# A change to a kernel

A Trainium2 kernel in raw Bass. Each change is traced through the code before it is run; then its result is given, and at the end why.

## The inputs

From the reference program:

~~~python
D_MODEL = 1024
BATCH = 1
SEQ = 1024
DEPTH = 2
N_HEADS_A = 8
HEAD_DIM_A = 64
ROPE_DIM_A = HEAD_DIM_A // 4
DILATED_BRANCHES = ((128, 1), (512, 4), (2048, 16))
MLA_HEADS = 8
MLA_NOPE = 64
MLA_ROPE = 32
MLA_V = 64
MLA_Q_RANK = 256
MLA_KV_RANK = 128
ROPE_THETA = 500000.0
Q_BLOCK = 128
MIX_A = N_HEADS_A * HEAD_DIM_A
MIX_B = MLA_HEADS * MLA_V
ATTN_IN = 3 * MIX_A + MLA_Q_RANK + MLA_KV_RANK + MLA_ROPE
D_INNER = 2 * D_MODEL
SSD_HEADDIM = 64
SSD_HEADS = D_INNER // SSD_HEADDIM
SSD_GROUPS = 4
D_STATE = 128
D_CONV = 4
CHUNK = 256
XBC_DIM = D_INNER + 2 * SSD_GROUPS * D_STATE
SSD_IN = D_INNER + XBC_DIM + SSD_HEADS
N_GROUPS = 4
EXPERTS_PER_GROUP = 8
N_EXPERTS = N_GROUPS * EXPERTS_PER_GROUP
TOP_K_IN_GROUP = 2
D_EXPERT = 512
MOE_BLOCK = 128
NORM_EPS = 1e-6
kernel_name = 'hybrid_dilated_mla_ssd_hmoe'
~~~

The reference program's inputs, by name, type and shape:

~~~text
x: float32 [1, 1024, 1024]
positions: int32 [1, 1024]
attn_norm: float32 [1, 1024]
w_in_attn: float32 [1, 1024, 1952]
mla_q_norm: float32 [1, 256]
w_uq: float32 [1, 256, 768]
mla_kv_norm: float32 [1, 128]
w_ukv: float32 [1, 128, 1024]
w_out_attn: float32 [1, 1024, 1024]
ssd_norm: float32 [1, 1024]
w_in_ssd: float32 [1, 1024, 5152]
conv_w: float32 [1, 4, 3072]
conv_b: float32 [1, 3072]
dt_bias: float32 [1, 32]
a_log: float32 [1, 32]
d_skip: float32 [1, 32]
gate_norm: float32 [1, 2048]
w_out_ssd: float32 [1, 2048, 1024]
moe_norm: float32 [2, 1024]
w_group: float32 [2, 1024, 4]
b_group: float32 [2, 4]
w_router: float32 [2, 1024, 32]
b_router: float32 [2, 32]
w_gate: float32 [2, 32, 1024, 512]
w_up: float32 [2, 32, 1024, 512]
w_down: float32 [2, 32, 512, 1024]
final_norm: float32 [1024]
~~~

## The kernel

This version passes the check below. Parts that the changes do not touch are left out, as marked.

~~~python
import math
from contextlib import ExitStack
import numpy as np
import concourse.bass as bass
from concourse import mybir
F32 = mybir.dt.float32
I32 = mybir.dt.int32
F32R = mybir.dt.float32r
ALU = mybir.AluOpType
ACT = mybir.ActivationFunctionType
AX = mybir.AxisListType
P = 128
D = 1024
S = 1024
NT = S // P
# ... lines 16 to 34 left out
NBLK = NE + 2 * S // P
# ... lines 36 to 51 left out
C_ID = 0
C_FREQ = C_ID + P
C_EARLY = C_FREQ + NFREQ
C_MASKA = C_EARLY
C_MASKB = C_MASKA + S
C_UPPER = C_MASKB + S
C_STRICT = C_UPPER + P
C_ONES = C_STRICT + P
C_IOTA = C_ONES + P
C_TOK = C_IOTA + P
C_DESC = C_TOK + 2 * NT
C_GDESC = C_DESC + EPG
C_BLK = C_GDESC + NG
NC_ = C_BLK + (NBLK - NE)
def constants():
    c = np.zeros((P, NC_), np.float32)
    c[:, C_ID:C_ID + P] = np.eye(P)
    q = np.arange(P)[:, None]
    dist = q + (S - P) - np.arange(S)[None, :]
    many = sum(((dist >= 0) & (dist <= w) & (dist % d == 0)).astype(np.float64) for w, d in BRANCHES)
    c[:, C_MASKA:C_MASKA + S] = np.where(many > 0, -np.log(np.maximum(many, 1)), -NEG)
    c[:, C_MASKB:C_MASKB + S] = np.where(dist >= 0, 0.0, -NEG)
    i = np.arange(P)[None, :]
    c[:, C_UPPER:C_UPPER + P] = q <= i
    c[:, C_STRICT:C_STRICT + P] = q < i
    c[:, C_ONES:C_ONES + P] = 1.0
    c[:, C_IOTA:C_IOTA + P] = i
    c[:, C_TOK:C_TOK + 2 * NT] = q + P * np.arange(2 * NT)[None, :] - NO_ROW
    def frequencies(rot):
        return (np.float32(THETA) ** (-np.arange(0, rot, 2, dtype=np.float32) / np.float32(rot))).astype(np.float32)
    c[:, C_FREQ:C_FREQ + NFREQ] = np.concatenate([s * frequencies(rot) for rot in (ROPE_A, ROPE_B) for s in (-1, 1)])
    c[:, C_DESC:C_DESC + EPG] = EPG - np.arange(EPG)
    c[:, C_GDESC:C_GDESC + NG] = NG - np.arange(NG)
    c[:, C_BLK:C_BLK + NBLK - NE] = np.arange(NBLK - NE)
    return c
PRIMED = 4
class Stage:
    spent = []
    def __init__(self, nc, name):
        self.nc, self.name, self.ctx, self.sems = nc, name, ExitStack(), []
    def __enter__(self):
        return self
    def sb(self, name, shape, dt=F32):
        return self.ctx.enter_context(self.nc.sbuf_tensor(f"{self.name}_{name}", shape, dt))
    def ps(self, name, shape, dt=F32):
        return self.ctx.enter_context(self.nc.psum_tensor(f"{self.name}_{name}", shape, dt))
    def sem(self, name):
        s = self.nc.alloc_semaphore(f"{self.name}_{name}")
        self.sems.append(s)
        return s
    def block(self, clear=True):
# ... lines 103 to 109 stand in the diff
            Stage.spent = Stage.spent + self.sems
class Names:
    pass
def bits(x):
    return x.bitcast(F32)
def split_product(nc, out, left, right, start, stop):
    (lh, ll), (rh, rl) = left, right
    nc.tensor.matmul(out, lh, rh, start=start, stop=False)
    nc.tensor.matmul(out, lh, rl, start=False, stop=False)
    return nc.tensor.matmul(out, ll, rh, start=False, stop=stop)
def keep_busy(nc, K, out, n):
    for _ in range(n):
        nc.tensor.transpose(out, K.ident, K.ident)
class Chain:
    def __init__(self, eng, sem, base=0):
        self.eng, self.sem, self.base, self.n = eng, sem, base, 0
    def __call__(self, ins):
        self.n += 1
        ins.then_inc(self.sem, 1)
        self.eng.wait_ge(self.sem, self.base + self.n)
LOW = QR + KVR + ROPE_B
BLOCKS = ((0, MIX_A), (MIX_A, MIX_A), (3 * MIX_A, LOW), (2 * MIX_A, MIX_A))
Q_BLK, K_BLK, L_BLK, V_BLK = range(4)
def project_stage(nc, K, A, F):
    UNITS = [(b, t) for b in range(len(BLOCKS)) for t in range(NT)]
    NU, NQK = len(UNITS), 2 * NT
    NW = ND * len(BLOCKS)
    RAW, RING, TOK, BANKS = 6, 9, 3, 3
    with Stage(nc, "proj") as st:
        HH, HL = (st.sb(n, [P, ND, S], F32R) for n in ("x_high", "x_low"))
        raw = [K.gain[:, j * HALF:(j + 1) * HALF] for j in range(2)] + [st.sb(f"raw{j}", [P, HALF]) for j in range(2, RAW)]
        wh, wl = ([st.sb(f"{n}{j}", [P, HALF], F32R) for j in range(RING)] for n in ("w_high", "w_low"))
        tok = [st.sb(f"tok{j}", [P, HA, DH]) for j in range(TOK)]
        cols = [st.sb(f"cols{a}", [P, HA // 2, P]) for a in range(2)]
        pos, posf = st.sb("pos", [NT, P], I32), st.sb("posf", [NT, P])
        ss, rstd = st.sb("ss", [P, NT]), st.sb("rstd", [P, NT])
        ss2, rstd2 = st.sb("ss2", [P, 2, NT]), st.sb("rstd2", [P, 2, NT])
        ta, tb = st.sb("rope_a", [P, HA, ROPE_A]), st.sb("rope_b", [P, HA, ROPE_A])
        kb = st.sb("rope_kb", [P, NT, ROPE_B])
        gains = st.sb("gain_rows", [2 * ND, P])
        junk2 = st.sb("junk2", [P, QR + KVR])
        ka = junk2[:, 0:NT * ROPE_B].rearrange("p (t n) -> p t n", n=ROPE_B)
        flat = F.low[:, :, :].rearrange("p t n -> p (t n)")
        junk, spare = flat[:, 2 * D:3 * D], st.sb("spare", [P, 1])
        ang, turns = (x[:, 0:NT * NFREQ].rearrange("p (t n) -> p t n", n=NFREQ) for x in (tok[1][:, :, :].rearrange("p h n -> p (h n)"), tok[2][:, :, :].rearrange("p h n -> p (h n)")))
        pm = [st.ps(f"pm{j}", [P, HALF]) for j in range(BANKS)]
        px = [st.ps(f"px{h}", [P, ND // 2, P]) for h in range(2)]
        pt = [st.ps(f"pt{a}", [P, HA // 2, P]) for a in range(2)]
        pp = st.ps("pp", [P, 4, P])
        consts_in, vecs_in, pos_in, rest_in, gains_out = (st.sem(n) for n in ("consts_in", "vecs_in", "pos_in", "rest_in", "gains_out"))
        x_loaded = [st.sem(f"x_loaded{t}") for t in range(NT)]
        raw_loaded = [st.sem(f"raw_loaded{j}") for j in range(RAW)]
        stored = [st.sem(f"stored{a}") for a in range(2)]
        pos_cast, pos_turned, angle, sine, gains_turned, gains_kept = (st.sem(n) for n in (
            "pos_cast", "pos_turned", "angle", "sine", "gains_turned", "gains_kept"))
        one, squares, mean, root, inverse, x_turned, x_high, x_low = (st.sem(n) for n in (
            "one", "squares", "mean", "root", "inverse", "x_turned", "x_high_ready", "x_low_ready"))
# ... lines 167 to 196 left out
        def _(sp):
# ... lines 198 to 205 left out
            def store(i):
# ... lines 207 to 209 left out
                sp.dma_start(dst[:, :, tile(t)], cols[i % 2][:, :, :]).then_inc(stored[i % 2], 16)
# ... lines 211 to 236 left out
            for a in range(2):
                sp.wait_ge(stored[a], 16 * (NQK // 2))
# ... lines 239 to 289 left out
        def _(act):
# ... lines 291 to 300 left out
            def take_root(t):
                act.wait_ge(mean, t + 1)
                nc.scalar.activation(rstd[:, t:t + 1], ss[:, t:t + 1], ACT.Sqrt).then_inc(root, 1)
# ... lines 304 to 327 left out
            nc.scalar.activation(spare[:, :], spare[:, :], ACT.Sqrt)
# ... lines 329 to 353 left out
        def _(dve):
# ... lines 355 to 360 left out
            def square(t):
# ... lines 362 to 366 left out
                V.tensor_scalar(ss[:, t:t + 1], ss[:, t:t + 1], 1.0 / D, EPS, ALU.mult, ALU.add).then_inc(mean, 1)
            def invert(t):
                dve.wait_ge(root, t + 1)
# ... lines 370 to 409 left out
            def keep(i):
                dve.wait_ge(turned, i + 1)
                if i >= 2:
                    dve.wait_ge(stored[i % 2], 16 * (i // 2))
# ... lines 414 to 442 left out
            V.memset(spare[:, :], 1.0).then_inc(one, 1)
# ... lines 444 to 617 left out
def attention_stage(nc, K, early_dma):
    PAIRS = (HA + HB) // 2
    STEPS = [(p, t) for p in range(PAIRS) for t in range(NT)]
    NS, RING, BANKS, EARLY = len(STEPS), 4, 2, HALF // P
    with Stage(nc, "att") as st:
        qk = [st.sb(f"qk{a}", [P, 4, S]) for a in range(2)]
        pr = [st.sb(f"pr{n}", [P, S]) for n in range(RING)]
# ... lines 625 to 627 left out
        sc = [st.ps(f"sc{a}", [P, S]) for a in range(2)]
# ... lines 629 to 737 left out
        def _(dve):
            def mask(s, a):
# ... lines 740 to 747 left out
                nc.vector.tensor_tensor_reduce(pr[n % RING][:, 0:w], sc[a][:, 0:w], m[:, S - w:S], 1.0, -NEG, ALU.add, ALU.min,
# ... lines 749 to 811 left out
def out_stage(nc, K, A):
    with Stage(nc, "out") as st:
        wh, wl = (st.sb(n, [P, ND, D], F32R) for n in ("w_high", "w_low"))
        oh, ol = ([st.sb(f"{n}{a}", [P, ND, P], F32R) for a in range(2)] for n in ("o_high", "o_low"))
        py = [st.ps(f"py{a}", [P, D]) for a in range(2)]
        junk, spare = st.sb("junk", [P, D]), st.sb("spare", [P, 1])
# ... lines 818 to 821 left out
        mean, root, rstd_ok = (st.sem(n) for n in ("mean", "root", "rstd_ready"))
# ... lines 823 to 848 left out
        def _(act):
# ... lines 850 to 858 left out
            nc.scalar.activation(spare[:, :], K.ones[:, 0:1], ACT.Sqrt)
# ... lines 860 to 866 left out
            act.wait_ge(mean, 1)
            nc.scalar.activation(K.rstd[:, 0:NT - 1], K.rstd[:, 0:NT - 1], ACT.Sqrt).then_inc(root, 1)
            square(NT - 1)
        @block.vector
        def _(dve):
# ... lines 872 to 882 left out
            for t in range(NT):
# ... lines 884 to 888 left out
                if t == NT - 2:
                    dve.wait_ge(squares, NT - 1)
                    V.tensor_scalar(K.rstd[:, 0:NT - 1], K.ssq[:, 0:NT - 1], 1.0 / D, EPS, ALU.mult, ALU.add).then_inc(mean, 1)
                    dve.wait_ge(root, 1)
                    V.reciprocal(K.rstd[:, 0:NT - 1], K.rstd[:, 0:NT - 1]).then_inc(rstd_ok, 1)
                    dve.wait_ge(rstd_ok, 1)
# ... lines 895 to 899 left out
def attention_layer(nc, K, A):
    with Stage(nc, "attn_layer") as outer:
        ctx, K.wo_loaded = outer.ctx, outer.sem("wo_loaded")
        def sb(name, shape):
            return ctx.enter_context(nc.sbuf_tensor(name, shape, F32))
        K.first, K.first_in = [K.gain[:, n * HALF:(n + 1) * HALF] for n in range(2)], outer.sem("first_in")
        K.kr_stored = outer.sem("shared_stored")
        K.q_stored, K.k_stored = ([outer.sem(f"{n}_stored{a}") for a in range(2)] for n in "qk")
        with ExitStack() as early:
            def tmp(name, shape, dt=F32):
                return early.enter_context(nc.sbuf_tensor(name, shape, dt))
# ... lines 911 to 916 left out
        K.B2, K.B1 = (sb(n, [P, ND, S]) for n in ("B2", "B1"))
        K.B3 = K.X
# ... lines 919 to 924 left out
def ssd_project_stage(nc, K, A):
# ... lines 926 to 928 left out
    NTILES, RAW, PAR, BANKS, RING = len(TILES), 3, range(2), 4, 3
# ... lines 930 to 952 left out
    with Stage(nc, "sproj") as st:
        raw = [K.gain[:, :], st.sb("raw1", [P, D]), K.pre[:, 4 * S + 2 * (LEFT + S):5 * S + 2 * (LEFT + S)]]
        with ExitStack() as early:
            hn = [early.enter_context(nc.sbuf_tensor(f"sproj_hn{a}", [P, D], F32))[:, :] for a in PAR]
# ... lines 957 to 961 left out
        acc, c, u = ([K.pre[:, first + a * w:first + (a + 1) * w] for a in PAR] for first, w in ((0, S), (2 * S, S), (4 * S, LEFT + S)))
        both = st.sb("z", [P, 2, GW])
# ... lines 964 to 968 left out
        ss, rstd, spare = st.sb("ss", [P, NT]), st.sb("rstd", [P, NT]), st.sb("spare", [P, 1])
# ... lines 970 to 985 left out
        squares, mean, root, inverted, scaled, x_turned, x_high, x_low, gained = (st.sem(n) for n in (
            "squares", "mean", "root", "inverted", "scaled", "x_turned", "x_high", "x_low", "gained"))
# ... lines 988 to 1011 left out
        def _(sp):
# ... lines 1013 to 1016 left out
            def rows_of(t):
                for k in PAR:
                    if t >= RING:
                        sp.wait_ge(added[k], t - RING + 1)
                    r = k * S + t * P
# ... lines 1022 to 1119 left out
        def _(act):
# ... lines 1121 to 1161 left out
            def take_root(t):
                act.wait_ge(mean, t + 1)
                nc.scalar.activation(ss[:, t:t + 1], ss[:, t:t + 1], ACT.Sqrt).then_inc(root, 1)
# ... lines 1165 to 1172 left out
            nc.scalar.activation(spare[:, :], K.ones[:, 0:1], ACT.Sqrt)
# ... lines 1174 to 1242 left out
        def _(dve):
# ... lines 1244 to 1265 left out
            def convolve(i):
# ... lines 1267 to 1272 left out
                V.tensor_scalar(acc[a][:, :], u[a][:, 0:S], tap[:, t, 0:1], None, ALU.mult).then_inc(steps, 1)
                for n in range(1, CONV):
                    dve.wait_ge(steps, (CONV - 1) * i + n)
                    last = V.scalar_tensor_tensor(out=acc[a][:, :], in0=u[a][:, n:n + S], scalar=tap[:, t, n:n + 1], in1=acc[a][:, :],
# ... lines 1277 to 1319 left out
            def average(t):
                dve.wait_ge(squares, t + 1)
                V.tensor_scalar(ss[:, t:t + 1], ss[:, t:t + 1], 1.0 / D, EPS, ALU.mult, ALU.add).then_inc(mean, 1)
            def invert(t):
                dve.wait_ge(root, t + 1)
# ... lines 1325 to 1391 left out
def scan_stage(nc, K, A, early_dma):
    GW, KT = HG * HD, HG * HD // P
    ITEMS = [(g, c) for g in range(G) for c in range(NT)]
    NI, RING, LOAD = len(ITEMS), 4, 4
    with Stage(nc, "scan") as st:
# ... lines 1397 to 1408 left out
        px, py = ([st.ps(f"{n}{a}", [P, GW]) for a in PAR] for n in ("px", "py"))
# ... lines 1410 to 1472 left out
        def _(pe):
# ... lines 1474 to 1487 left out
            def back(n):
# ... lines 1489 to 1513 left out
            for n in range(NI):
                if n + 1 < NI:
                    front(n + 1)
                back(n)
# ... lines 1518 to 1558 left out
        def _(dve):
# ... lines 1560 to 1580 left out
            def back(n):
# ... lines 1582 to 1604 left out
            for n in range(NI):
                if n + 1 < NI:
                    front(n + 1)
                back(n)
# ... lines 1609 to 1638 left out
def ssd_out_stage(nc, K, A):
# ... lines 1640 to 1642 left out
    with Stage(nc, "sout") as st:
# ... lines 1644 to 1648 left out
        py = [st.ps(f"py{a}", [P, D]) for a in range(2)]
        junk = st.sb("junk", [P, D])
        mean, root, rstd_ok, scaled, turned, high_ok, low_ok, w_high, w_low, done, added, squares, gain_in = (st.sem(n) for n in (
            "mean", "root", "rstd_ready", "scaled", "turned", "high_ready", "low_ready", "w_high_ready", "w_low_ready",
# ... lines 1653 to 1667 left out
        def _(act):
# ... lines 1669 to 1674 left out
            act.wait_ge(mean, 1)
            nc.scalar.activation(K.ss[:, :, :], K.ss[:, :, :], ACT.Sqrt).then_inc(root, 1)
# ... lines 1677 to 1695 left out
            act.wait_ge(mean, 2)
            nc.scalar.activation(K.rstd[:, 0:NT - 1], K.rstd[:, 0:NT - 1], ACT.Sqrt).then_inc(root, 1)
            square(ITEMS - 1)
        @block.vector
        def _(dve):
# ... lines 1701 to 1712 left out
            V.tensor_scalar(K.ss[:, :, :], K.ss[:, :, :], 1.0 / (DI // G), EPS, ALU.mult, ALU.add).then_inc(mean, 1)
            dve.wait_ge(root, 1)
            V.reciprocal(K.ss[:, :, :], K.ss[:, :, :]).then_inc(rstd_ok, 1)
            dve.wait_ge(rstd_ok, 1)
# ... lines 1717 to 1737 left out
            V.tensor_scalar(K.rstd[:, 0:NT - 1], K.ssq[:, 0:NT - 1], 1.0 / D, EPS, ALU.mult, ALU.add).then_inc(mean, 1)
            dve.wait_ge(root, 2)
            V.reciprocal(K.rstd[:, 0:NT - 1], K.rstd[:, 0:NT - 1]).then_inc(rstd_ok, 1)
            dve.wait_ge(rstd_ok, 2)
# ... lines 1742 to 1778 left out
def ssd_layer(nc, K, A):
    with Stage(nc, "ssd_layer") as outer:
        ctx, K.wo_loaded = outer.ctx, outer.sem("wo_loaded")
        def sb(name, shape):
            return ctx.enter_context(nc.sbuf_tensor(name, shape, F32))
        K.heads, K.ss = sb("heads", [P, 7, NT, HS]), sb("gate_ss", [P, NT, G])
        W = HG * HALF
        X = HG * HD // P * HALF
        K.pre = sb("pre", [P, W + X + 2 * (HALF + CONV - 1)])
        K.sums = K.pre[:, 0:W].rearrange("p (h n) -> p h n", n=HALF)
        K.xT = K.pre[:, W:W + X].rearrange("p (k n) -> p k n", n=HALF)
        K.bT, K.cT = (K.pre[:, W + X + n * HALF:W + X + (n + 1) * HALF] for n in range(2))
        K.first_loaded, K.first_sums = outer.sem("first_loaded"), outer.sem("first_sums")
        def first_operands(sp):
            sp.dma_start(K.bT, K.XC[DI // P, :, 0:HALF]).then_inc(K.first_loaded, 16)
            sp.dma_start(K.cT, K.XC[DI // P + G, :, 0:HALF]).then_inc(K.first_loaded, 16)
            sp.dma_start(K.xT, K.XC[0:HG * HD // P, :, 0:HALF].rearrange("k p n -> p k n")).then_inc(K.first_loaded, 16)
            sp.dma_start(K.sums, K.CSR[0:HG, 0:HALF].partition_broadcast(P)).then_inc(K.first_sums, 16)
        K.first_operands = first_operands
        with ExitStack() as early:
            K.HH, K.HL = (early.enter_context(nc.sbuf_tensor(f"ssd_{n}", [P, ND, S], F32R)) for n in ("high", "low"))
            ssd_project_stage(nc, K, A)
        K.w_out = sb("w_out", [P, DI // P // 2, D])
        K.y_first = [sb(f"y_first{a}", [P, G // 2, DI // G]) for a in range(2)]
        K.y_loaded = [outer.sem(f"y_loaded{a}") for a in range(2)]
        def out_weights(sp, k):
            if k < DI // P // 2:
                sp.dma_start(K.w_out[:, k, :], A["w_out_ssd"][k * P:(k + 1) * P, :]).then_inc(K.wo_loaded, 16)
        scan_stage(nc, K, A, out_weights)
        ssd_out_stage(nc, K, A)
def plan_stage(nc, K, A, layer, M, first_weights):
    C, T2, RING, CH = K.consts, 2 * NT, 4, 2 * P
    PACK = 4096
    HALVES = P // 2 + NL
    with Stage(nc, f"plan{layer}") as st:
        wr = st.sb("wr", [P, ND, NL])
        rstd = K.rstd
        gf = K.gain
        hn = K.hn_first + [st.sb(f"hn{a}", [P, D])[:, :] for a in range(2, RING)]
        hT = [st.sb(f"hT{a}", [P, ND, CH]) for a in range(2)]
        lt, fold = st.sb("lt", [HALVES, S]), st.sb("fold", [HALVES, NL])
        L = st.sb("L", [P, NT, NL])
        gm, gv, m1, m2, ex, den, gden = (st.sb(n, [P, NT]) for n in ("gm", "gv", "m1", "m2", "ex", "den", "gden"))
        eden = [st.sb(f"eden{k}", [P, NT]) for k in range(2)]
        goh, gt = st.sb("goh", [P, NT, NG]), st.sb("gt", [P, NT, NG])
        pick = st.sb("pick", [P, NT, EPG, NG])
        ing, et = st.sb("ing", [P, NT, EPG]), st.sb("et", [P, NT, EPG])
        oh = [st.sb(f"oh{k}", [P, NT, EPG]) for k in range(2)]
        either = st.sb("either", [P, NT, EPG])
        choice = st.sb("choice", [P, 2, NT, NE])
        both = st.sb("both", [P, NT, NE])
        before = st.sb("before", [P, NT, NE])
        cum = st.sb("cum", [P, NT, NE])
        prod = st.sb("prod", [P, 2, NT, NE])
        count, more, diag = (st.sb(n, [P, NE]) for n in ("count", "more", "diag"))
        mine = st.sb("mine", [P, 1])
        rank, extra, where, expert, start, first = (st.sb(n, [P, T2]) for n in ("rank", "extra", "where", "expert", "start", "first"))
        planf = st.sb("planf", [P, 1 + NE])
        row1, col1 = st.sb("row1", [P, T2, P]), st.sb("col1", [P, T2, NBLK])
        second = st.sb("second", [P, NBLK])
        tp = [st.ps(f"tp{a}", [P, ND, P]) for a in range(2)]
        lg = [st.ps(f"lg{a}", [P, HALF]) for a in range(2)]
# ... lines 1841 to 1848 stand in the diff
            "chain", "exp_in", "exp_done", "chosen", "counted", "mine_ready", "firsts", "one_hot", "placed", "cleared"))
        stored = [st.sem(f"stored{a}") for a in range(RING)]
        block = st.block()
        @block.sync
        def _(sp):
            for j in range(2):
                sp.dma_start(wr[:, j * (ND // 2):(j + 1) * (ND // 2), :],
                             A["w_route"][layer].rearrange("(k p j) n -> j p k n", p=P, j=2)[j]).then_inc(wr_loaded, 16)
            for s in M.primed:
                sp.sem_inc(s, PRIMED)
            for t in range(NT):
                if t >= 2:
                    sp.wait_ge(rows, t - 1)
                sp.dma_start(K.HN[t * P:(t + 1) * P, :], hn[t % RING]).then_inc(stored[t % RING], 16)
            first_weights(sp)
            for a in range(RING):
                sp.wait_ge(stored[a], 16 * (NT // RING))
# ... lines 1866 to 1875 stand in the diff
                if t >= 2:
                    pe.wait_ge(rows, t - 1)
                    pe.wait_ge(kept, t - 1)
                for j in range(ND):
                    last = nc.tensor.transpose(tp[t % 2][:, j, :], hn[t % RING][:, j * P:(j + 1) * P], K.ident)
                last.then_inc(turned, 1)
            def logits_of(j):
                pe.wait_ge(kept, 2 * j + 2)
                if j >= 2:
                    pe.wait_ge(lt_ok, j - 1)
                for k in range(ND):
                    first = k % 2 * P // 2
                    last = nc.tensor.matmul(lg[j % 2][first:first + NL, 0:CH], wr[:, k, :], hT[j % 2][:, k, :], start=(k < 2), stop=(k >= ND - 2))
                last.then_inc(by_expert, 1)
            def keep_busy(n):
                for _ in range(n):
                    nc.tensor.matmul(tp[0][:, 0:4, :], K.ident, C[:, C_UPPER:C_UPPER + HALF], start=True, stop=True)
            def turn_back(j):
                pe.wait_ge(lt_ok, j + 1)
                for t in (2 * j, 2 * j + 1):
                    last = nc.tensor.matmul(plogits[:, t, :], lt[:, t * P:(t + 1) * P], fold[:, :], start=True, stop=True)
                last.then_inc(logits, 1)
            turn(0)
            turn(1)
            pe.wait_ge(wr_loaded, 32)
            pe.wait_ge(fold_ok, 1)
            for j in range(NT // 2):
                if j + 1 < NT // 2:
                    turn(2 * j + 2)
                    turn(2 * j + 3)
                logits_of(j)
                if j:
                    turn_back(j - 1)
            turn_back(NT // 2 - 1)
            keep_busy(6)
            pe.wait_ge(chosen, 1)
            nc.tensor.matmul(pcum[:, 1, :, :], K.ones, both[:, :, :], start=True, stop=True)
            nc.tensor.matmul(pcum[:, 0, :, :], K.strict, both[:, :, :], start=True, stop=True).then_inc(counted, 1)
            keep_busy(2)
            pe.wait_ge(mine_ok, 1)
            nc.tensor.matmul(pfirst, mine[:, 0:1].to_broadcast([P, P]), K.strict[:, 0:NE], start=True, stop=True).then_inc(firsts, 1)
            keep_busy(8)
            for n in range(T2):
                if n % NT == 0:
                    pe.wait_ge(onehot, n // NT + 1)
                last = nc.tensor.matmul(ptab, row1[:, n, :], col1[:, n, :], start=(n == 0), stop=(n == T2 - 1))
            last.then_inc(placed, 1)
        @block.scalar
        def _(act):
            act.wait_ge(mean, 1)
            nc.scalar.activation(rstd[:, NT - 1:], rstd[:, NT - 1:], ACT.Sqrt).then_inc(root, 1)
            def keep_logits(j):
                act.wait_ge(by_expert, j + 1)
                act.wait_ge(lt_clear, 1)
# ... lines 1930 to 1946 left out
        def _(dve):
            step = Chain(dve, chain)
            V = nc.vector
            def over(x, shape, axis):
                return x.unsqueeze(axis).to_broadcast(shape)
# ... lines 1952 to 1964 left out
            V.tensor_scalar(rstd[:, NT - 1:], K.ssq[:, NT - 1:], 1.0 / D, EPS, ALU.mult, ALU.add).then_inc(mean, 1)
            V.tensor_tensor(fold[:, :], K.ident[0:HALVES, 0:NL], K.ident[0:HALVES, P // 2:P // 2 + NL], ALU.add).then_inc(fold_ok, 1)
            for t in range(2, NT):
                if t == NT - 1:
                    dve.wait_ge(root, 1)
                    V.reciprocal(rstd[:, t:], rstd[:, t:]).then_inc(rstd_ok, 1)
                    dve.wait_ge(rstd_ok, 1)
                if t >= RING:
                    dve.wait_ge(turned, t - RING + 1)
                    dve.wait_ge(stored[t % RING], 16 * (t // RING))
# ... lines 1975 to 1991 left out
            V.tensor_tensor(both[:, :, :].rearrange("p t (g e) -> p t g e", g=NG), *chosen_of(either), ALU.mult).then_inc(chosen, 1)
            V.tensor_tensor(ex[:, :], m2[:, :], m1[:, :], ALU.subtract).then_inc(expin, 1)
            for k in range(2):
                step(V.tensor_tensor(choice[:, k, :, :].rearrange("p t (g e) -> p t g e", g=NG), *chosen_of(oh[k]), ALU.mult))
            for k in range(2):
                step(V.scalar_tensor_tensor(out=expert[:, k * NT:(k + 1) * NT], in0=gden[:, :], scalar=-float(EPG), in1=eden[k][:, :],
                                            op0=ALU.mult, op1=ALU.subtract))
            step(V.tensor_scalar(expert[:, :], expert[:, :], float(NG * EPG + EPG), None, ALU.add))
            dve.wait_ge(counted, 1)
            step(V.tensor_reduce(count[:, :], pcum[:, 1, :, :].rearrange("p t e -> p e t"), AX.X, ALU.add))
            step(V.tensor_scalar(more[:, :], count[:, :], -1.0, 0.0, ALU.add, ALU.max))
            whole(more[:, :], more[:, :], P)
            V.tensor_tensor_reduce(diag[:, :], more[:, :], K.ident[:, 0:NE], 1.0, 0.0, ALU.mult, ALU.add, mine[:, :]).then_inc(mine_ok, 1)
            step(V.memset(before[:, 0, :], 0.0))
            for t in range(NT - 1):
                step(V.tensor_tensor(before[:, t + 1, :], before[:, t, :], pcum[:, 1, t, :], ALU.add))
            step(V.tensor_tensor(cum[:, :, :], before[:, :, :], pcum[:, 0, :, :], ALU.add))
            dve.wait_ge(firsts, 1)
            step(V.scalar_tensor_tensor(out=cum[:, :, :], in0=over(pfirst, [P, NT, NE], 1), scalar=float(PACK), in1=cum[:, :, :],
                                        op0=ALU.mult, op1=ALU.add))
            for k in range(2):
                step(V.tensor_tensor(prod[:, k, :, :], choice[:, k, :, :], cum[:, :, :], ALU.mult))
            step(V.tensor_reduce(rank[:, :], prod[:, :, :, :].rearrange("p k t e -> p (k t) e"), AX.X, ALU.add))
            for part, unit in ((first, PACK), (extra, P)):
                whole(part[:, :], rank[:, :], unit)
                step(V.scalar_tensor_tensor(out=rank[:, :], in0=part[:, :], scalar=-float(unit), in1=rank[:, :], op0=ALU.mult, op1=ALU.add))
            step(V.tensor_tensor(start[:, :], first[:, :], extra[:, :], ALU.add))
            step(V.scalar_tensor_tensor(out=start[:, :], in0=start[:, :], scalar=float(NE - 1), in1=expert[:, :], op0=ALU.add, op1=ALU.subtract))
            step(V.tensor_scalar(extra[:, :], extra[:, :], 0.0, None, ALU.is_gt))
            step(V.tensor_tensor(start[:, :], start[:, :], extra[:, :], ALU.mult))
            step(V.tensor_tensor(where[:, :], expert[:, :], start[:, :], ALU.add))
            for h in range(2):
                part = slice(h * NT, (h + 1) * NT)
                shape = [P, NT, NBLK]
                V.tensor_tensor(row1[:, part, :], over(C[:, C_IOTA:C_IOTA + P], [P, NT, P], 1), over(rank[:, part], [P, NT, P], 2), ALU.is_equal)
                step(V.tensor_tensor(col1[:, part, :], over(C[:, C_IOTA:C_IOTA + NBLK], shape, 1), over(where[:, part], shape, 2), ALU.is_equal))
                V.tensor_tensor(col1[:, part, :], col1[:, part, :], over(C[:, C_TOK + h * NT:C_TOK + (h + 1) * NT], shape, 2),
                                ALU.mult).then_inc(onehot, 1)
            dve.wait_ge(expd, 2)
            step(V.tensor_reduce(gv[:, :], gt[:, :, :], AX.X, ALU.add))
            step(V.tensor_scalar(den[:, :], ex[:, :], 1.0, None, ALU.add))
            step(V.tensor_tensor(den[:, :], den[:, :], gv[:, :], ALU.mult))
            step(V.reciprocal(K.weight[:, 0, :], den[:, :]))
            step(V.tensor_tensor(K.weight[:, 1, :], K.weight[:, 0, :], ex[:, :], ALU.mult))
            step(V.memset(M.tokens[:, NBLK:], NO_ROW))
            step(V.tensor_tensor(M.upto[:, :], pfirst, more[:, :], ALU.add))
            step(V.tensor_copy(planf[:, 1:1 + NE], C[:, C_IOTA:C_IOTA + NE]))
            step(V.tensor_scalar(planf[:, 0:1], M.upto[:, NE - 1:NE], 1.0, None, ALU.add))
            whole(planf[:, 0:1], planf[:, 0:1], 2)
            step(V.tensor_scalar(planf[:, 0:1], planf[:, 0:1], float(NE // 2 - 1), None, ALU.add))
            step(V.tensor_copy(M.plan[:, 0:1 + NE], planf[:, :]))
# ... lines 2043 to 2049 stand in the diff
    FK = DE // P
    PIECES, AHEAD = 12, 3
    HALF_K = ND // 2
    with Stage(nc, f"moe{layer}") as st:
        wh, wl = ([st.sb(f"{n}{j}", [P, PIECE], F32R) for j in range(SPLIT_SLOTS)] for n in ("w_high", "w_low"))
        pick, back = ([st.sb(f"{n}{a}", [P, 1], I32) for a in range(2)] for n in ("pick", "back"))
        spare, unused = st.sb("spare", [P, 4], I32), st.sb("unused", [P, 4], I32)
        xg, gathered = M.xg, M.gathered
        xh, xl = ([st.sb(f"{n}{a}", [P, ND, P], F32R) for a in range(2)] for n in ("x_high", "x_low"))
        sg, hid = st.sb("sg", [P, DE]), st.sb("hid", [P, DE])
        owner = hid[:, :].rearrange("p (b e) -> p b e", e=NE)
        ownerf = sg[:, 0:NBLK - NE]
        hh, hl = ([st.sb(f"{n}{a}", [P, FK, P], F32R) for a in range(2)] for n in ("h_high", "h_low"))
        y = [st.sb(f"y{a}", [P, D]) for a in range(2)]
        pg, pu = st.ps("pg", [P, DE]), st.ps("pu", [P, DE])
        px, ph = st.ps("px", [P, FK, P]), st.ps("ph", [P, FK, P])
        py = [st.ps(f"py{a}", [P, D]) for a in range(2)]
        w_high, w_low, w_used, x_turned, x_high, x_low = M.w_high, M.w_low, M.w_used, M.x_turned, M.x_high, M.x_low
        h_turned, h_high, h_low, silu_done, hid_ok, y_kept = M.h_turned, M.h_high, M.h_low, M.silu_done, M.hid_ok, M.y_kept
        stored = [st.sem(f"stored{a}") for a in range(2)]
        picked, ready = M.picked, M.ready
        cleared, owners, planned = (st.sem(n) for n in ("cleared", "owners", "planned"))
        block = st.block(clear=False)
        def rounds_less_one(eng):
            return eng.value_load(M.plan[0:1, 0:1], min_val=NE // 2 - 1, max_val=NBLK // 2 - 1)
        def turned_first(a):
            return py[a][:, :].rearrange("p (k n) -> p k n", n=P)
        def ahead(i, c):
            return (i, c + AHEAD) if c + AHEAD < PIECES else (i + 1, c + AHEAD - PIECES)
        @block.sync
        def _(sp):
            n = rounds_less_one(sp)
            sp.wait_ge(planned, 1)
            def expert(b):
                return sp.value_load(M.plan[0:1, bass.ds(b + 1, 1)], min_val=0, max_val=NE - 1)
            def load(i, c, e):
                j = c % RAW_SLOTS
                sp.wait_ge(w_low, i * PIECES + (c - RAW_SLOTS + 1) + PRIMED)
                sp.dma_start(M.place(c), M.piece(c, e)).then_inc(M.raw_loaded[j], 16)
            with sp.Fori(0, n) as i:
                e = [expert(i * 2), expert(i * 2 + 1)]
                for c in range(RAW_SLOTS, PIECES):
                    load(i, c, e[BLOCK_OF[c]])
                e = [expert(i * 2 + 2), expert(i * 2 + 3)]
                for c in range(RAW_SLOTS):
                    load(i + 1, c, e[BLOCK_OF[c]])
            e = [expert(n * 2), expert(n * 2 + 1)]
            for c in range(RAW_SLOTS, PIECES):
                load(n, c, e[BLOCK_OF[c]])
            if layer:
                sp.dma_start(K.gain[:, :], A["final_norm"].partition_broadcast(P)).then_inc(K.final_in, 16)
            for a in range(2):
                sp.wait_ge(stored[a], n * 16 + 32)
            for k in range(2):
                sp.dma_start(K.y_rows[k], Y[k * S:k * S + P, :]).then_inc(K.y_in[k], 16)
        @block.gpsimd
        def _(pool):
            n = rounds_less_one(pool)
            def gather(b, a, done):
                nc.gpsimd.tensor_copy(pick[a][:, :], M.tokens[:, bass.ds(b, 1)]).then_inc(picked[a], 1)
                pool.wait_ge(picked[a], done + 1 + PRIMED)
                nc.gpsimd.tensor_tensor(spare[:, a:a + 1], pick[a][:, :], pick[a][:, :], ALU.add)
                nc.gpsimd.indirect_dma_start(out=xg[a][:, :], out_offset=None, in_=K.HN[:, :],
                                             in_offset=bass.IndirectOffsetOnAxis(ap=pick[a][:, :], axis=0),
                                             bounds_check=S - 1, oob_is_err=False).then_inc(gathered[a], 16)
            def scatter(i, a):
                pool.wait_ge(stored[a], i * 16 + 16)
                nc.gpsimd.tensor_copy(back[a][:, :], M.rows[:, bass.ds(i * 2 + a, 1)]).then_inc(ready[a], 1)
                pool.wait_ge(ready[a], i + 1 + PRIMED)
                pool.wait_ge(y_kept, i * 2 + a + 1 + PRIMED)
# ... lines 2120 to 2129 stand in the diff
                pool.dma_start(K.unused[a * P:(a + 1) * P, :], unused[:, :]).then_inc(stored[a], 16)
            for a in range(2):
                pool.wait_ge(gathered[a], 16)
                pool.wait_ge(x_turned, 2 * (a + 1) + PRIMED)
                gather(2 + a, a, 0)
            with pool.Fori(0, n) as i:
                for a in range(2):
                    pool.wait_ge(gathered[a], i * 16 + 32)
                    pool.wait_ge(x_turned, i * 4 + (4 + 2 * (a + 1)) + PRIMED)
                    gather(i * 2 + (4 + a), a, i + 1)
                for a in range(2):
                    scatter(i, a)
            for a in range(2):
                scatter(n, a)
                pool.wait_ge(gathered[a], n * 16 + 32)
            pool.nop()
        @block.tensor
        def _(pe):
            n = rounds_less_one(pe)
            def turn_x(i, a, half):
                seq = 2 * a + half
                pe.wait_ge(gathered[a], i * 16 + 16)
                pe.wait_ge(x_low, i * 4 + seq + PRIMED)
                for j in range(FK):
                    c = (half * FK + j) * P
                    last = nc.tensor.transpose(px[:, j, :], xg[a][:, c:c + P], K.ident)
                last.then_inc(x_turned, 1)
            def first(i, c, a, out, half):
                j = c % SPLIT_SLOTS
                h, l = (w[j][:, :].rearrange("p (k n) -> p k n", n=DE) for w in (wh, wl))
                pe.wait_ge(w_low, i * PIECES + c + 1 + PRIMED)
                for k in range(HALF_K):
                    kk = half * HALF_K + k
                    x = k % 2 * (ND // 2) + kk // 2
                    last = split_product(nc, out[:, :], (xh[a][:, x, :], xl[a][:, x, :]), (h[:, k, :], l[:, k, :]), kk == 0, kk == ND - 1)
                last.then_inc(w_used, 1)
            def down(i, c, a, half):
                j = c % SPLIT_SLOTS
                h, l = (w[j][:, :].rearrange("p (k n) -> p k n", n=D) for w in (wh, wl))
                pe.wait_ge(w_low, i * PIECES + c + 1 + PRIMED)
                for k in range(FK // 2):
                    kk = half * (FK // 2) + k
                    for cols in (slice(0, HALF), slice(HALF, D)):
                        last = split_product(nc, py[a][:, cols], (hh[a][:, kk, :], hl[a][:, kk, :]), (h[:, k, cols], l[:, k, cols]),
                                             kk == 0, kk == FK - 1)
                last.then_inc(w_used, 1)
            def turn_h(i, a):
                pe.wait_ge(hid_ok, i * 2 + a + 1 + PRIMED)
                pe.wait_ge(h_low, i * 2 + a + PRIMED)
                for j in range(FK):
                    last = nc.tensor.transpose(ph[:, j, :], hid[:, j * P:(j + 1) * P], K.ident)
                last.then_inc(h_turned, 1)
            def round_(i, more):
                pe.wait_ge(x_low, i * 4 + 2 + PRIMED)
                pe.wait_ge(silu_done, i * 2 + PRIMED)
                first(i, 0, 0, pg, 0)
                first(i, 1, 0, pg, 1)
                pe.wait_ge(hid_ok, i * 2 + PRIMED)
                first(i, 2, 0, pu, 0)
                first(i, 3, 0, pu, 1)
                if more:
                    turn_x(i + 1, 0, 0)
                pe.wait_ge(x_low, i * 4 + 4 + PRIMED)
                pe.wait_ge(silu_done, i * 2 + 1 + PRIMED)
                first(i, 4, 1, pg, 0)
                first(i, 5, 1, pg, 1)
                turn_h(i, 0)
                if more:
                    turn_x(i + 1, 0, 1)
                pe.wait_ge(hid_ok, i * 2 + 1 + PRIMED)
# ... lines 2200 to 2214 left out
            for a in range(2):
                pe.wait_ge(gathered[a], 16)
                for j in range(ND):
                    last = nc.tensor.transpose(turned_first(a)[:, j, :], xg[a][:, j * P:(j + 1) * P], K.ident)
# ... lines 2219 to 2223 left out
            for a in range(2):
                pe.wait_ge(stored[a], n * 16 + 32)
        @block.scalar
        def _(act):
# ... lines 2228 to 2245 left out
            def keep_y(i, a):
                act.wait_ge(w_used, i * PIECES + (2 * a + 10) + PRIMED)
                act.wait_ge(stored[a], i * 16 + 16)
# ... lines 2249 to 2288 left out
        def _(dve):
# ... lines 2290 to 2336 left out
            V.tensor_tensor(owner, M.upto[:, :].unsqueeze(1).to_broadcast(shape),
                            C[:, C_BLK:C_BLK + NBLK - NE].unsqueeze(2).to_broadcast(shape), ALU.is_le).then_inc(owners, 1)
            dve.wait_ge(owners, 1)
            V.tensor_reduce(ownerf, owner, AX.X, ALU.add).then_inc(owners, 1)
            dve.wait_ge(owners, 2)
            V.tensor_scalar(ownerf, ownerf, float(NE - 1), None, ALU.min).then_inc(owners, 1)
            dve.wait_ge(owners, 3)
            V.tensor_copy(M.plan[:, 1 + NE:], ownerf).then_inc(planned, 1)
# ... lines 2345 to 2352 left out
def combine_stage(nc, K, name, final=None):
    RING, OUT = 4, 4
    with Stage(nc, name) as st:
        rows = [[K.y_rows[k]] + [st.sb(f"rows{k}{a}", [P, D])[:, :] for a in range(1, RING)] for k in range(2)]
        junk, spare = st.sb("junk", [P, D]), st.sb("spare", [P, 1])
# ... lines 2358 to 2364 left out
        squares, mean, root, inverted, scaled, turned, kept, high_ok, lowered = (st.sem(n) for n in (
            "squares", "mean", "root", "inverted", "scaled", "turned", "kept", "high_ready", "lowered"))
        stored = [st.sem(f"stored{a}") for a in range(OUT)]
# ... lines 2368 to 2371 left out
        def _(sp):
            for t in range(1, NT):
                for k in range(2):
                    if t >= RING:
                        sp.wait_ge(added[k], t - RING + 1)
                    r = k * S + t * P
                    sp.dma_start(rows[k][t % RING], K.Y[r:r + P, :]).then_inc(got[k][t % RING], 16)
        @block.vector
        def _(dve):
# ... lines 2381 to 2390 left out
            def average(t):
                dve.wait_ge(squares, t + 1)
                V.tensor_scalar(ss[:, t:t + 1], ss[:, t:t + 1], 1.0 / D, EPS, ALU.mult, ALU.add).then_inc(mean, 1)
            def invert(t):
                dve.wait_ge(root, t + 1)
                V.reciprocal(rstd[:, t:t + 1], ss[:, t:t + 1]).then_inc(inverted, 1)
            def finish(t):
                if final is not None:
# ... lines 2399 to 2401 left out
                    if t >= OUT:
                        dve.wait_ge(stored[t % OUT], 16 * (t // OUT))
# ... lines 2404 to 2424 left out
        def _(act):
# ... lines 2426 to 2430 left out
            def take_root(t):
                act.wait_ge(mean, t + 1)
                nc.scalar.activation(ss[:, t:t + 1], ss[:, t:t + 1], ACT.Sqrt).then_inc(root, 1)
# ... lines 2434 to 2441 left out
            def store(t):
                for n, cols in enumerate(parts(t)):
                    act.wait_ge(scaled, t + 1 + n)
                    act.dma_start(K.out[t * P:(t + 1) * P, cols], hn[t % OUT][:, cols]).then_inc(stored[t % OUT], 16)
            nc.scalar.activation(spare[:, :], K.ones[:, 0:1], ACT.Sqrt)
# ... lines 2447 to 2459 left out
            if final is not None:
                for a in range(OUT):
                    act.wait_ge(stored[a], 16 * (NT // OUT + (a == OUT - 1)))
# ... lines 2463 to 2482 left out
def moe_layer(nc, K, A, layer):
    M = Names()
    with Stage(nc, f"moes{layer}") as st:
        M.raw = [st.sb(f"raw{j}", [P, PIECE]) for j in range(RAW_SLOTS)]
        M.raw_loaded = [st.sem(f"raw_loaded{j}") for j in range(RAW_SLOTS)]
        M.plan, M.upto = st.sb("plan", [P, 1 + NBLK], I32), st.sb("upto", [P, NE])
        M.tokens, M.rows = st.sb("tokens", [P, NBLK + 4], I32), st.sb("rows", [P, NBLK], I32)
        source = {kind: A[f"w_{kind}"][layer].rearrange("e (k p j) n -> e p k (j n)", p=P, j=2) for kind in ("gate", "up")}
        source['down'] = A["w_down"][layer].rearrange("e (k p) n -> e p k n", p=P)
        def piece(c, e):
            w = source[KIND_OF[c]]
            k = w.shape[2] // 2
            return w[bass.ds(e, 1), :, c % 2 * k:(c % 2 + 1) * k, :].rearrange("a p k n -> p (a k) n")
        def place(c):
            return M.raw[c % RAW_SLOTS][:, :].rearrange("p (k n) -> p k n", n=D)
        M.piece, M.place = piece, place
# ... lines 2499 to 2501 left out
        M.xg = [st.sb(f"xg{a}", [P, D]) for a in range(2)]
        M.gathered = [st.sem(f"gathered{a}") for a in range(2)]
        M.w_high, M.w_low, M.w_used = (st.sem(n) for n in ("w_high_ready", "w_low_ready", "w_used"))
        M.x_turned, M.x_high, M.x_low = (st.sem(n) for n in ("x_turned", "x_high_ready", "x_low_ready"))
        M.h_turned, M.h_high, M.h_low = (st.sem(n) for n in ("h_turned", "h_high_ready", "h_low_ready"))
        M.silu_done, M.hid_ok, M.y_kept = (st.sem(n) for n in ("silu_done", "hidden", "y_kept"))
        M.picked, M.ready = ([st.sem(f"{n}{a}") for a in range(2)] for n in ("picked", "back_ready"))
        M.primed = [M.w_high, M.w_low, M.w_used, M.x_turned, M.x_high, M.x_low, M.h_turned, M.h_high, M.h_low,
                    M.silu_done, M.hid_ok, M.y_kept, *M.picked, *M.ready]
        plan_stage(nc, K, A, layer, M, first_weights)
        expert_stage(nc, K, A, layer, M)
def program(nc, A, out):
    K = Names()
    Stage.spent = []
    K.out = out
    K.QA = nc.dram_tensor("QA", (HA, DH, S), F32).ap()
    K.KA = nc.dram_tensor("KA", (HA, DH, S), F32).ap()
    K.QB = nc.dram_tensor("QB_", (HB, KB, S), F32).ap()
    K.KB = nc.dram_tensor("KB_", (HB, KB, S), F32).ap()
    K.HN = nc.dram_tensor("HN", (S, D), F32).ap()
    K.Z, K.YS = (nc.dram_tensor(n, (S, DI), F32).ap() for n in ("Z", "YS"))
    K.XC = nc.dram_tensor("XC", (XBC // P, P, S), F32).ap()
    K.CSR = nc.dram_tensor("CSR", (HS, S), F32).ap()
    K.G = nc.dram_tensor("G", (2, D), F32).ap()
    K.unused = nc.dram_tensor("unused", (2 * P, 4), I32).ap()
    K.Y = nc.dram_tensor("Y", (2 * S, D), F32).ap()
    with ExitStack() as ctx:
        def sb(name, shape):
            return ctx.enter_context(nc.sbuf_tensor(name, shape, F32))
        K.X, K.consts, K.vecs = sb("X", [P, NT, D]), sb("consts", [P, NC_]), sb("vecs", [P, NV])
        K.gain = sb("gain", [P, D])
        K.ssq, K.weight = sb("ssq", [P, NT]), sb("weight", [P, 2, NT])
        c = K.consts
        K.ident = c[:, C_ID:C_ID + P]
        K.maskA, K.maskB = c[:, C_MASKA:C_MASKA + S], c[:, C_MASKB:C_MASKB + S]
        K.y_rows = K.hn_first = [K.maskA, K.maskB]
        K.rstd = sb("rstd", [P, NT])
        whole = ctx.enter_context(Stage(nc, "whole"))
        K.y_in, K.final_in = [whole.sem(f"y_in{k}") for k in range(2)], whole.sem("final_in")
        K.upper, K.strict, K.ones = (c[:, n:n + P] for n in (C_UPPER, C_STRICT, C_ONES))
# ... lines 2542 to 2548 left out
def arrange(inputs):
# ... lines 2550 to 2560 left out
    conv = np.concatenate([a["conv_w"][0], a["conv_b"][0][None]], axis=0)
    wr = np.concatenate([a["w_group"], a["w_router"]], axis=2)
    out = {
        "consts": constants(), "vecs": np.concatenate(vecs, axis=1),
        "x": a["x"].reshape(S, D), "positions": a["positions"].reshape(S),
        "w_in_attn": a["w_in_attn"][0],
        "w_uq": np.concatenate([uq[:, :, NOPE:], uq[:, :, :NOPE]], axis=2).reshape(QR, HB * KB),
# ... lines 2568 to 2574 left out
def declare(nc, arrays):
    A = {n: nc.dram_tensor(f"in_{n}", v.shape, mybir.dt.from_np(v.dtype), kind="ExternalInput").ap() for n, v in arrays.items()}
    out = nc.dram_tensor("out", (S, D), F32, kind="ExternalOutput").ap()
    program(nc, A, out)
def kernel(**inputs):
# ... lines 2580 to 2585 left out
    return r.results[0]["out"].reshape(1, S, D)
~~~

## The check

Each version is built for the chip and then run in the instruction-level simulator with its race detector on. The run must end, and the outputs must be finite and agree with the reference within bounds. A version can fail by a data race, a semaphore race, a deadlock, NaN or inf, wrong values, a read of memory that it has not written, or a refusal by the build. The simulator fills memory that was never written with NaN and refuses most reads of bytes that still belong to an earlier tile. The race detector takes semaphore waits and drains, with what follows from them, as order. Queue order serves between TensorE's matmuls and transposes, except in the row-tile case below; on another engine it does not order a compute instruction's write after an earlier compute instruction's read, whatever the distance. It also counts as data races, when nothing orders them, two engines on one PSUM bank and 32-partition quadrant, reads included; two matmuls from different row tiles of one tiling mode into one bank and quadrant; and two Pool instructions in which different Q7 cores both read or both write the same 16 partitions, the cores being counted from each operand's start partition. A wait on an engine's compute instruction covers its earlier compute instructions. Most reads of SBUF or PSUM bytes last written under another tensor's name are refused, padding included.

## Change 1, to the kernel above

~~~diff
--- before.py
+++ after.py
@@ -103,7 +103,7 @@
         if clear and Stage.spent:
             self.nc.clear_and_free_semaphores(Stage.spent)
             Stage.spent = []
-        return self.ctx.enter_context(self.nc.Block())
+        return self.ctx.enter_context(self.nc.Block(no_gpsimd_drain=True))
     def __exit__(self, kind, *rest):
         self.ctx.close()
         if kind is None:
@@ -1841,8 +1841,8 @@
         plg, pcum = st.ps("plg", [P, HALF]), st.ps("pcum", [P, 2, NT, NE])
         plogits = plg[:, 0:NT * NL].rearrange("p (t n) -> p t n", n=NL)
         ptab, pfirst = lg[0][:, 0:NBLK], lg[1][:, 0:NE]
-        wr_loaded, fold_ok, lt_clear, mean, root, rstd_ok = (st.sem(n) for n in (
-            "wr_loaded", "fold_ready", "logits_cleared", "mean", "root", "rstd_ok"))
+        wr_loaded, fold_ok, lt_clear, mean, root, rstd_ok, tokens_ok = (st.sem(n) for n in (
+            "wr_loaded", "fold_ready", "logits_cleared", "mean", "root", "rstd_ok", "tokens_ready"))
         rows, turned, kept, by_expert, lt_ok, logits = (st.sem(n) for n in (
             "rows", "turned", "kept", "by_expert", "logits_kept", "logits"))
         chain, expin, expd, chosen, counted, mine_ok, firsts, onehot, placed, cleared = (st.sem(n) for n in (
@@ -1866,10 +1866,16 @@
         @block.gpsimd
         def _(pool):
             nc.gpsimd.memset(lt[P // 4:P // 2, :], 0.0).then_inc(lt_clear, 1)
-            pool.wait_ge(lt_clear, 1)
             for a in range(2):
                 nc.gpsimd.memset(M.xg[a][:, :], 0.0).then_inc(cleared, 1)
             pool.wait_ge(cleared, 2)
+            for a in range(RING):
+                pool.wait_ge(stored[a], 16 * (NT // RING))
+            pool.wait_ge(tokens_ok, 1)
+            for a in range(2):
+                nc.gpsimd.indirect_dma_start(out=M.xg[a][:, :], out_offset=None, in_=K.HN[:, :],
+                                             in_offset=bass.IndirectOffsetOnAxis(ap=M.tokens[:, a:a + 1], axis=0),
+                                             bounds_check=S - 1, oob_is_err=False).then_inc(M.gathered[a], 16)
         @block.tensor
         def _(pe):
             def turn(t):
@@ -2043,7 +2049,7 @@
             dve.wait_ge(placed, 1)
             step(V.tensor_scalar(second[:, :], ptab, float(S - NO_ROW), -float(S), ALU.is_ge, ALU.mult))
             V.scalar_tensor_tensor(out=M.tokens[:, 0:NBLK], in0=ptab, scalar=float(NO_ROW), in1=second[:, :], op0=ALU.add,
-                                   op1=ALU.add)
+                                   op1=ALU.add).then_inc(tokens_ok, 1)
             step(V.tensor_scalar(M.rows[:, :], ptab, float(NO_ROW), None, ALU.add))
 def expert_stage(nc, K, A, layer, M):
     Y = K.Y
@@ -2120,10 +2126,6 @@
                 nc.gpsimd.tensor_tensor(spare[:, 2 + a:3 + a], back[a][:, :], back[a][:, :], ALU.add)
                 nc.gpsimd.indirect_dma_start(out=Y[:, :], out_offset=bass.IndirectOffsetOnAxis(ap=back[a][:, :], axis=0),
                                              in_=y[a][:, :], in_offset=None, bounds_check=2 * S - 1, oob_is_err=False).then_inc(stored[a], 16)
-            for a in range(2):
-                nc.gpsimd.indirect_dma_start(out=xg[a][:, :], out_offset=None, in_=K.HN[:, :],
-                                             in_offset=bass.IndirectOffsetOnAxis(ap=M.tokens[:, a:a + 1], axis=0),
-                                             bounds_check=S - 1, oob_is_err=False).then_inc(gathered[a], 16)
             nc.gpsimd.memset(unused[:, :], 0).then_inc(cleared, 1)
             pool.wait_ge(cleared, 1)
             for a in range(2):
~~~

### Trace

1. The diff, hunk by hunk.
- Hunk 1: `Stage.block` opens every stage's block with `no_gpsimd_drain=True`. It touches the end of all stages, the Pool queue and `Stage.spent`.
- Hunk 2: a new semaphore `tokens_ok` in `plan_stage`.
- Hunk 3: Pool in `plan_stage` loses `pool.wait_ge(lt_clear, 1)`. It gains waits on `stored[0..3]` and `tokens_ok`, then two indirect gathers `K.HN` to `M.xg[a]`, indexed by `M.tokens[:, a:a + 1]`, incrementing `M.gathered[a]` by 16.
- Hunk 4: the Vector write of `M.tokens[:, 0:NBLK]` increments `tokens_ok`.
- Hunk 5: the same two gathers leave the start of Pool's stream in `expert_stage`.

2. The removed `lt_clear` wait, as data order. The memset writes `lt[32:64, :]`; the next Pool instructions write `M.xg[0]` and `M.xg[1]`, different tensors. Do different Q7 cores write the same 16 partitions? Counted from each start partition, core 0 writes partitions 32 to 47 of `lt` and partitions 0 to 15 of `xg`, while core 2 writes partitions 32 to 47 of `xg`. So partitions 32 to 47 are written by core 0 in the first instruction and by core 2 in the second; partitions 48 to 63 by core 1 and core 3. The check counts "two Pool instructions in which different Q7 cores both read or both write the same 16 partitions, the cores being counted from each operand's start partition" as a data race. The rule is worded on partitions, with no condition of shared bytes.

3. What orders that pair now? The new stream reads:
`nc.gpsimd.memset(lt[P // 4:P // 2, :], 0.0).then_inc(lt_clear, 1)`
`nc.gpsimd.memset(M.xg[a][:, :], 0.0).then_inc(cleared, 1)` for a = 0, 1
`pool.wait_ge(cleared, 2)`.
Nothing stands between the first and the second. The wait on `cleared` comes after both and orders only later work. The other waiter, `act.wait_ge(lt_clear, 1)`, holds ScalarE, not Pool. The Trainium skill, page "GPSIMD Engine Reference", states that consecutive Pool instructions are no barrier between cores: a core starts the next instruction when its own share is done. The two `xg` memsets both start at partition 0, so each 16 partitions belong to the same core in both, and that pair needs no wait. The `lt` memset is the one with the shifted start, and the deleted line was the only order between it and `xg[0]`. Under the stated rule this is an unordered pair on every schedule, at the start of `plan0`.

4. One reservation. If the detector asked for overlapping bytes as well, `lt` and `M.xg` are separate allocations and the pair would be clean. The printed rule lists this case beside the PSUM bank rule, which also needs no common bytes, so the partition reading is the one the text supports.

5. Is `lt` still finished for its readers? ScalarE waits on `lt_clear` at 1 in `keep_logits`, and `turn_back` waits on `lt_ok`. Pool's `wait_ge(cleared, 2)` covers the earlier memset too, so the memsets are complete before the block ends. Closed by those lines.

6. The moved gathers, destination. `M.xg[a]` is written by the memset under its own name, and `pool.wait_ge(cleared, 2)` precedes the DMA. Rows skipped by `bounds_check=S - 1` keep 0.0. In layer 1, `M.xg` is a new tensor, zeroed again first.

7. The moved gathers, source. SP stores tile t = 0..7 of `K.HN` with `stored[t % 4]` += 16: t = 0, 4 on slot 0; 1, 5 on slot 1; 2, 6 on slot 2; 3, 7 on slot 3. Each ends at 32, and `16 * (NT // RING)` = 32. Pool waits for the final value on all four, which only the full count meets, so all 1024 rows have landed.

8. The moved gathers, indices. NT = 8; columns 0 and 1 of `M.tokens` lie in `0:NBLK`, written by the `scalar_tensor_tensor` that now increments `tokens_ok` once. The increment is on the producing instruction and Pool waits for 1. That instruction had no increment before, so it carries a single one. The next Vector instruction writes `M.rows`, with its own `step`. The memset of `M.tokens[:, NBLK:]` is earlier and covered. No later writer of `M.tokens` is printed. The index operand is I32 in SBUF, the same operand as in the removed block.

9. Deadlock? Pool waits on `stored` (SP, depending on `rows`) and on `tokens_ok` (Vector, after `placed`). The only thing another engine needs from Pool in this stage is `lt_clear`, incremented before any Pool wait. No cycle forms.

10. `M.gathered` across the stage boundary. It belongs to the outer stage `moes{layer}`, and `expert_stage` opens with `clear=False`, so nothing clears it in between. Values per a: 16 from the moved gather. `pool.wait_ge(gathered[a], 16)` then `gather(2 + a, a, 0)` gives 32. Trip i = 0 waits 32 and raises to 48; trip i = 7 waits 144 and raises to 160; trip n-1 waits 16n + 16 and raises to 16n + 32; the tail waits `n * 16 + 32`. TensorE waits `gathered[a]` at 16 before its first transposes of `xg[a]`. The counts equal the old ones, and the removed block held no waits.

11. The dropped drain. In `expert_stage` the gathers are awaited at `n * 16 + 32`, and the scatters and the `unused` stores by `sp.wait_ge(stored[a], n * 16 + 32)` and the matching TensorE wait: 16 + 16(n + 1). The `spare` adds on Pool carry no increment; after the last one in `scatter(n, 1)` no Pool compute instruction with an awaited increment is printed before `pool.nop()`. Does the next stage's reuse of `spare`'s bytes stay ordered? That depends on what the block end does without the Pool drain, which the Trainium skill does not say. A race there is possible, and it lies later than step 3.

12. The Pool stream of the SSD scan stage is left out, so the effect of hunk 1 on it cannot be traced.

13. Weighing. The gathers are closed on destination, source and indices by the waits on `cleared`, `stored` and `tokens_ok`, and the semaphore counts hold. First in rank is the pair of memsets in `plan0`: `lt` from partition 32 and `xg[0]` from partition 0, cores 0 and 2 writing partitions 32 to 47 with no wait between, present on every schedule. Second, only possible, is the unawaited `spare` write at the end of `expert_stage`. Both are of the same kind. The forecast is a data race reported at the start of the first plan stage.

Verdict before the run: it fails with a data race (chance of passing: 17 in 100).

### Result

The version failed with a data race.

~~~text
RaceCondition: Serialization hazard (Pool instruction with Q7 core 0 writing SBUF partitions 32-47 then Pool instruction with Q7 core 2 writing SBUF partitions 32-47): the earlier instruction is Pool instruction #5 and engine Pool is only synchronized with Pool instructions through #4 when the current instruction issues; two Q7 cores both reading, or both writing, the same 16 SBUF partitions at the same time can corrupt data and hang the Pool engine (seen on trn2 hardware). Make the Pool engine wait for the earlier instruction's completion before it issues the current one.
Earlier instruction:
I-7226 :  PL Memset out=[dt.float32@plan0_lt_set+32768:[[1024, 32], [1, 1024]]] mode=Const constant=0  update:S[plan0_logits_cleared]++1
Current instruction:
I-7227 :  PL Memset out=[dt.float32@moes0_xg0_set:[[1024, 128], [1, 1024]]] mode=Const constant=0  update:S[plan0_cleared]++1
~~~

## Trying a fix

Step 3 found this: #5 is the `lt` memset, core 0 on partitions 32-47; the current instruction is the `moes0_xg0` memset, core 2 there; Pool is synchronized through #4 only. The deleted `lt_clear` wait returns. Step 11's unawaited last `spare` add also gets an awaited successor.

~~~diff
--- before.py
+++ after.py
@@ -1867,4 +1867,5 @@
         def _(pool):
             nc.gpsimd.memset(lt[P // 4:P // 2, :], 0.0).then_inc(lt_clear, 1)
+            pool.wait_ge(lt_clear, 1)
             for a in range(2):
                 nc.gpsimd.memset(M.xg[a][:, :], 0.0).then_inc(cleared, 1)
@@ -2145,4 +2146,6 @@
                 scatter(n, a)
                 pool.wait_ge(gathered[a], n * 16 + 32)
+            nc.gpsimd.memset(unused[:, :], 0).then_inc(cleared, 1)
+            pool.wait_ge(cleared, 2)
             pool.nop()
         @block.tensor
~~~

The first wait completes the `lt` memset before `xg[0]` is written. The second memset raises `cleared` from 1 to 2, and its wait covers the last `spare` add; both stores of `unused` were awaited through `stored[a]` before. No allocation grows. The remaining risk is an unawaited Pool instruction in the left-out SSD stages, now without a drain at the block's end, so a pass is likely but not sure. Chance of passing: 80 in 100.

The patched version passed the check.

The run confirms that the restored `lt_clear` wait removes the race; the patched version was not run on a chip. The patch cures the fault. It gives up the overlap of the `lt` and `xg[0]` memsets, so that one deletion is undone, while the moved gathers and `no_gpsimd_drain=True` stay. The added `unused` memset and `pool.wait_ge(cleared, 2)` were never tested apart, so their need is unproven.

## Why change 1 failed

The case turns on the check's rule for Pool: two instructions in which different Q7 cores both read or both write the same 16 partitions need a wait or an explicit drain that orders them, whether or not bytes are shared, with cores counted from each operand's start partition. Before the change, `pool.wait_ge(lt_clear, 1)` supplied it. On trn2, such a meeting has been seen to corrupt data and hang the engine, as the message says; whether the two cores meet depends on timing.

The trace in hindsight. Steps 2 and 3 decided it. The result settles step 4's reservation: the two tensors share no bytes and the pair was still refused. Step 11's possible second fault lies after the point where the failing run stopped, and the patched version puts an awaited memset behind the last `spare` add, so neither run shows whether that write alone would race. Step 12 rested on left-out lines; the patched version keeps `no_gpsimd_drain=True` and passed, so the check found no fault in that stage.

To carry over. When a wait between two Pool instructions is removed, compare their operands' start partitions: if different cores then both read or both write the same 16 partitions, the check needs some wait or explicit drain that orders the two, even though the tensors are separate.
